# A change to a kernel

A Trainium2 kernel in raw Bass. Each change is traced through the code before it is run; then its result is given, and at the end why.

## The inputs

From the reference program:

~~~python
D_MODEL = 1024
BATCH = 1
SEQ = 1024
DEPTH = 2
GRID_W = 64
CTX_LEN = 256
ROPE_THETA = 10000.0
Q_BLOCK = 128
EPS = 1e-6
HALF_WIDTH = D_MODEL // 2
A_HEAD_DIM = 64
A_HEADS = HALF_WIDTH // A_HEAD_DIM
A_KV_HEADS = 2
A_WIDTH = A_HEADS * A_HEAD_DIM
A_KV_WIDTH = A_KV_HEADS * A_HEAD_DIM
B_HEAD_DIM = 128
B_HEADS = HALF_WIDTH // B_HEAD_DIM
B_WIDTH = B_HEADS * B_HEAD_DIM
B_CONV = 3
B_CHUNK = 128
IN_EVEN = A_WIDTH + 2 * A_KV_WIDTH + 4 * B_WIDTH + 4 * B_HEADS
MIX_EVEN = A_WIDTH + B_WIDTH
C_HEAD_DIM = 64
C_V_DIM = 2 * C_HEAD_DIM
C_HEADS = HALF_WIDTH // C_V_DIM
C_WIDTH = C_HEADS * C_V_DIM
D_HEADS = 4
D_Q_LORA = 256
D_KV_LORA = 128
D_NOPE = 64
D_ROPE = 32
D_V_DIM = HALF_WIDTH // D_HEADS
D_WIDTH = D_HEADS * D_V_DIM
IN_ODD = 3 * C_WIDTH + D_Q_LORA + D_KV_LORA + D_ROPE
MIX_ODD = C_WIDTH + D_WIDTH
N_EXPERTS = 32
N_GROUPS = 4
TOP_K = 2
D_EXPERT = 512
MOE_BLOCK = 128
kernel_name = "hybrid_gqa_mlstm_diffattn_mla_moe_prefix_dit"
~~~

The reference program's inputs, by name, type and shape:

~~~text
x: float32 [1, 1024, 1024]
c: float32 [1, 1024]
ctx: float32 [1, 256, 1024]
c_ctx: float32 [1024]
w_ada: float32 [2, 1024, 6144]
b_ada: float32 [2, 6144]
g_mix: float32 [2, 1024]
g_ffn: float32 [2, 1024]
e_w_in: float32 [1, 1024, 2832]
e_w_out: float32 [1, 1024, 1024]
e_g_q: float32 [1, 64]
e_g_k: float32 [1, 64]
e_conv_w: float32 [1, 3, 1024]
e_conv_b: float32 [1, 1024]
e_b_gates: float32 [1, 16]
e_g_h: float32 [1, 512]
o_w_in: float32 [1, 1024, 1952]
o_w_out: float32 [1, 1024, 1024]
o_g_qc: float32 [1, 64]
o_g_kc: float32 [1, 64]
o_lam: float32 [1, 4, 64]
o_g_sub: float32 [1, 128]
o_g_cq: float32 [1, 256]
o_w_uq: float32 [1, 256, 384]
o_g_ckv: float32 [1, 128]
o_w_ukv: float32 [1, 128, 768]
o_g_qd: float32 [1, 96]
o_g_kd: float32 [1, 96]
w_router: float32 [1024, 32]
b_router: float32 [32]
w1: float32 [2, 32, 1024, 512]
w3: float32 [2, 32, 1024, 512]
w2: float32 [2, 32, 512, 1024]
~~~

## The kernel

This version passes the check below. Parts that the changes do not touch are left out, as marked.

~~~python
# ... lines 1 to 3 stand in the diff
from concourse import mybir
F32 = mybir.dt.float32
I32 = mybir.dt.int32
U32 = mybir.dt.uint32
F32R = mybir.dt.float32r
ALU = mybir.AluOpType
ACT = mybir.ActivationFunctionType
AX = mybir.AxisListType
P = 128
D = 1024
KD = D // P
SEQ, CTX = 1024, 256
T = SEQ + CTX
# ... lines 17 to 22 left out
BH, BD = 4, 128
# ... lines 24 to 27 left out
DK = DN + DR
CW = CH * CV
IN_ODD = 3 * CW + DQL + DKL + DR
# ... lines 31 to 37 stand in the diff
        self.sem, self.base, self.k = nc.alloc_semaphore(name), 0, 0
    def up(self, k=1):
        self.k += k
        return self.sem, k
    def now(self):
        return self.sem, self.base + self.k
    def turn(self, i, per):
        if i is None:
            return
        self.start = self.base + self.k if not hasattr(self, "start") or self.start is None else self.start
        self.base, self.k, self.per = self.start + i * per, 0, per
    def turned(self, turns):
        assert self.k == self.per, (self.k, self.per)
        self.base, self.k, self.start = self.start + turns * self.per, 0, None
# ... lines 52 to 56 left out
    for _ in range(3):
# ... lines 58 to 72 left out
def modulation(nc, g, A, L):
    NB = 4
    NCH = 2 * 6 * D // 512
    RING, LOW_RING = 4, 2
    with nc.cleanup_on_exit():
        last = nc.alloc_sbuf_tensor("wa_last", [P, KD * 512], F32)
# ... lines 79 to 83 left out
        th = nc.alloc_sbuf_tensor("th", [P, 2 * KD], F32)
        cs = nc.alloc_sbuf_tensor("cs", [P, 2, KD], F32)
        cs4 = nc.alloc_sbuf_tensor("cs4", [P, 4, KD], F32R)
        hi = nc.alloc_sbuf_tensor("wa_hi", [P, RING, 512], F32R)
        lo = nc.alloc_sbuf_tensor("wa_lo", [P, LOW_RING, 512], F32R)
        both = nc.alloc_sbuf_tensor("mod_both", [P, 2, 4, 2], F32)
# ... lines 90 to 96 left out
        w_in = [nc.alloc_semaphore(f"w_in{b}") for b in range(NB)]
# ... lines 98 to 100 left out
        used, hi_ready, lo_ready = (nc.alloc_semaphore("mod_" + n) for n in ("used", "hi_ready", "lo_ready"))
# ... lines 102 to 130 left out
            def _(pool):
                pool.dma_start(g.x_dram[0:CTX, :], A["ctx"].rearrange("b t d -> (b t) d")).then_inc(x_copied, 16)
                pool.dma_start(g.x_dram[CTX:T, :], A["x"].rearrange("b t d -> (b t) d")).then_inc(x_copied, 16)
                pool.wait_ge(x_copied, 32)
# ... lines 135 to 244 left out
    for first, second, op, at in ((cos, sin, ALU.subtract, 0), (sin, cos, ALU.add, 1)):
# ... lines 246 to 251 left out
def walk_tiles(eng, tile, c=None, per=0):
# ... lines 253 to 265 left out
    first = isinstance(i, int) and i == 0 and h == 0
    return first, final, final and h == 1, (i, 0) if h else (i - 1, 1), (i + 1, 0) if h else (i, 1)
def modulation_of(g, layer, i, h, k):
    kind = 1 if isinstance(i, int) and i == 0 else 0
# ... lines 270 to 277 left out
        hT = nc.alloc_sbuf_tensor("hT", [P, 2, KD, P], F32)
        S = Shared()
        qk = nc.alloc_sbuf_tensor("qk", [P, QK], F32)
        S.sq = nc.alloc_sbuf_tensor("sq", [P, QK], F32)
        S.nrm = nc.alloc_sbuf_tensor("nrm", [P, QK], F32)
        qkr = S.sq
        S.ra = nc.alloc_sbuf_tensor("ra", [P, AH + AKV, AD // 2], F32)
        S.rb = nc.alloc_sbuf_tensor("rb", [P, AH + AKV, AD // 2], F32)
        vo = nc.alloc_sbuf_tensor("vo", [P, 2 * BW], F32)
        S.ss = nc.alloc_sbuf_tensor("hn_ss", [P, 16], F32)
        S.r = nc.alloc_sbuf_tensor("hn_r", [P, 16], F32)
        S.s1 = nc.alloc_sbuf_tensor("hn_s1", [P, 16], F32)
        S.s2 = nc.alloc_sbuf_tensor("hn_s2", [P, 16], F32)
# ... lines 291 to 294 left out
        def s(name):
            return nc.alloc_semaphore("ep_" + name)
        x_sq, xh_ready = s("x_sq"), s("xh_ready")
        x_in = [s("x_in0"), s("x_in1")]
        t_done, h_act, h_dve = s("t_done"), s("h_act"), s("h_dve")
# ... lines 300 to 307 left out
            def _(sp):
                for h in range(2):
                    sp.dma_start(x[:, h, :], g.x_dram[h * P:(h + 1) * P, :]).then_inc(x_in[h], 16)
                with sp.Fori(0, PAIRS - 1) as j:
                    for h in range(2):
                        sp.wait_ge(t_done, j * 4 + 2 * h + 2)
                        sp.dma_start(x[:, h, :], g.x_dram[bass.ds(j * 256 + (2 + h) * P, P), :]).then_inc(x_in[h], 16)
            @block.gpsimd
            def _(pool):
                pool.memset(zeros[:, :], 0.0).then_inc(zeroed, 1)
                pool.wait_ge(zeroed, 1)
                rows = g.y_dram.rearrange("(b p) d -> p b d", p=P)
                for half in range(2):
                    pool.dma_start(rows[:, :, half * 512:(half + 1) * 512],
                                   zeros[:, :].unsqueeze(1).to_broadcast([P, MAXB, 512])).then_inc(filled, 16)
                pool.wait_ge(filled, 32)
# ... lines 324 to 499 left out
    def s(name):
        return nc.alloc_semaphore("ml_" + name)
# ... lines 502 to 674 left out
                def own():
                    dve.wait_ge(*c.now())
# ... lines 677 to 809 left out
    def s(name):
        return nc.alloc_semaphore(tag + name)
# ... lines 812 to 816 left out
        ps_t = nc.alloc_psum_tensor(tag + "ps_t", [P, 512], F32)
# ... lines 818 to 820 left out
        mixed, t_done, t_out, o_done, o_out = s("mixed"), s("t_done"), s("t_out"), s("o_done"), s("o_out")
        def walk(eng, visit, start=None, own=None, per_job=0):
# ... lines 823 to 940 left out
                def own():
                    dve.wait_ge(*c.now())
# ... lines 943 to 994 left out
        self.turns, self.ntiles, self.scale, self.jobs, self.stage = turns, ntiles, scale, jobs, stage
# ... lines 996 to 1014 left out
        mm = pe.matmul(ps[:, k * P:(k + 1) * P], col[:, k:k + 1].to_broadcast([P, P]), g.ident, start=True, stop=True)
# ... lines 1016 to 1019 left out
    def s(name):
        return nc.alloc_semaphore(tag + name)
# ... lines 1022 to 1024 left out
    for _, kind in tiles:
        if kind not in kinds:
# ... lines 1027 to 1031 left out
        rows = nc.alloc_sbuf_tensor(tag + "rows", [P, NROW, D], F32)
# ... lines 1033 to 1047 left out
        w_in = [s(f"w_in{n}") for n in range(4)]
# ... lines 1049 to 1085 left out
                def own():
                    pool.wait_ge(*pc.now())
# ... lines 1088 to 1203 left out
                def own():
                    dve.wait_ge(*c.now())
# ... lines 1206 to 1250 left out
    M.heads, M.rows = BH, L.hb[:, :, :]
# ... lines 1252 to 1261 left out
    def s(name):
        return nc.alloc_semaphore("op_" + name)
# ... lines 1264 to 1266 left out
        hT = nc.alloc_sbuf_tensor("op_hT", [P, 2, KD, P], F32)
        qk = nc.alloc_sbuf_tensor("op_qk", [P, QK], F32)
        S = Shared()
        S.sq, S.nrm, gains = L.spare[:, 0:QK], L.spare[:, QK:2 * QK], L.spare[:, 2 * QK:3 * QK]
        gqk = gains.rearrange("p (n d) -> p n d", d=CD)
        qkr = S.sq
        S.ra = nc.alloc_sbuf_tensor("op_ra", [P, NH, CD // 2], F32)
        S.rb = nc.alloc_sbuf_tensor("op_rb", [P, NH, CD // 2], F32)
        S.ss = nc.alloc_sbuf_tensor("op_ss", [P, 16], F32)
        S.r = nc.alloc_sbuf_tensor("op_r", [P, 16], F32)
        S.s1 = nc.alloc_sbuf_tensor("op_s1", [P, 16], F32)
        S.s2 = nc.alloc_sbuf_tensor("op_s2", [P, 16], F32)
# ... lines 1279 to 1281 left out
        w_in, x_sq, xh_ready, g_in = s("w_in"), s("x_sq"), s("xh_ready"), s("g_in")
        x_in = [s("x_in0"), s("x_in1")]
        t_done, h_act, h_dve = s("t_done"), s("h_act"), s("h_dve")
# ... lines 1285 to 1289 left out
            def _(sp):
                for k in range(KD):
                    sp.dma_start(w[:, k, :], A["o_w_in"][0, k * P:(k + 1) * P, :]).then_inc(w_in, 16)
                for name, (at, width) in GO.items():
                    src = A[name].rearrange("a b d -> a (b d)") if name == "o_lam" else A[name]
                    sp.dma_start(L.go[:, at:at + width], src.partition_broadcast(P)).then_inc(g_in, 16)
                for h in range(2):
                    sp.dma_start(x[:, h, :], g.x_dram[h * P:(h + 1) * P, :]).then_inc(x_in[h], 16)
                with sp.Fori(0, PAIRS - 1) as j:
                    for h in range(2):
                        sp.wait_ge(t_done, j * 4 + 2 * h + 2)
                        sp.dma_start(x[:, h, :], g.x_dram[bass.ds(j * 256 + (2 + h) * P, P), :]).then_inc(x_in[h], 16)
# ... lines 1302 to 1445 left out
    def s(name):
        return nc.alloc_semaphore("ol_" + name)
# ... lines 1448 to 1455 left out
        S = Shared()
        S.sq, S.nrm = L.spare[:, 0:2 * NH * DK], L.spare[:, 2 * NH * DK:4 * NH * DK]
        S.ra = nc.alloc_sbuf_tensor("ol_ra", [P, NH, DR // 2], F32)
        S.rb = nc.alloc_sbuf_tensor("ol_rb", [P, NH, DR // 2], F32)
        S.ss, S.r, S.s1, S.s2 = (nc.alloc_sbuf_tensor("ol_" + n, [P, 2 * NT], F32) for n in ("ss", "r", "s1", "s2"))
        e12 = nc.alloc_sbuf_tensor("ol_e12", [P, 2], F32)
        ps_t = nc.alloc_psum_tensor("ol_ps_t", [P, 512], F32)
        ps_u = nc.alloc_psum_tensor("ol_ps_u", [P, 3, 512], F32)
        ps_x = nc.alloc_psum_tensor("ol_ps_x", [P, 2, 2, 512], F32)
        c = Count(nc, "ol_dve_step")
        w_in, lam_sum, lam_exp = s("w_in"), s("lam_sum"), s("lam_exp")
        zs_ready, t_done, t_out, u_done, u_act, u_dve = s("zs_ready"), s("t_done"), s("t_out"), s("u_done"), s("u_act"), s("u_dve")
        qk_ready, x_done, x_act, x_dve = s("qk_ready"), s("x_done"), s("x_act"), s("x_dve")
        def walk(eng, turn, c=None, per=0):
            with eng.Fori(0, PAIRS - 1) as i:
                if c:
                    c.turn(i, per)
                turn(i, False)
            if c:
                c.turned(PAIRS - 1)
            turn(PAIRS - 1, True)
        with nc.Block() as block:
            @block.sync
            def _(sp):
                sp.dma_start(wuq[:, :, :], A["o_w_uq"][0].rearrange("(k p) n -> p k n", p=P)).then_inc(w_in, 16)
                sp.dma_start(wukv[:, :], A["o_w_ukv"][0]).then_inc(w_in, 16)
# ... lines 1482 to 1546 left out
                def own():
                    dve.wait_ge(*c.now())
# ... lines 1549 to 1631 left out
def odd_mix(g, A, L):
    M = Shared()
# ... lines 1634 to 1636 left out
    M.heads, M.rows = CH, L.cat[:, :, 0:CW]
# ... lines 1638 to 1642 left out
def route(nc, g, A, layer, R, nt):
    tag = f"rt{layer}_"
    n, m = nt * NE, nt * NG
    def s(name):
        return nc.alloc_semaphore(tag + name)
    with nc.cleanup_on_exit():
        def sb(name, cols, dt=F32):
# ... lines 1650 to 1664 stand in the diff
        consts, tok_ready, assigned, counted, placed, cleared, scattered, listed = (
            s("consts"), s("tok_ready"), s("assigned"), s("counted"), s("placed"), s("cleared"), s("scattered"), s("listed"))
        def ge(ap):
            return ap[:, 0:n].rearrange("p (a e) -> p a e", e=PER)
        def te(ap):
            return ap[:, 0:n].rearrange("p (t e) -> p t e", e=NE)
        with nc.Block() as block:
            @block.gpsimd
# ... lines 1673 to 1679 stand in the diff
                pool.wait_ge(tok_ready, 1)
                pool.wait_ge(cleared, 16)
                pool.wait_ge(placed, 1)
                for k in range(2 * nt):
                    pool.indirect_dma_start(out=R.list_dram, out_offset=bass.IndirectOffsetOnAxis(slot_i[:, k:k + 1].bitcast(U32), 0),
# ... lines 1685 to 1697 stand in the diff
                pe.matmul(ps_a[:, 0:n], g.consts[:, 2 * P:3 * P], tmp[:, 0:n], start=True, stop=True)
                pe.matmul(ps_b[:, 0:n], g.ones, tmp[:, 0:n], start=True, stop=True).then_inc(counted, 1)
            @block.vector
            def _(dve):
                def own():
# ... lines 1703 to 1709 stand in the diff
                    dve.tensor_reduce(top2, src3, AX.X, ALU.max).then_inc(*c.up())
                    own()
                    dve.tensor_tensor(one3, src3, top2.unsqueeze(2).to_broadcast(wide), ALU.is_equal).then_inc(*c.up())
                    own()
                    key3 = key[:, 0:groups * count].rearrange("p (a e) -> p a e", e=count)
                    dve.tensor_tensor(key3, one3, down[:, PER - count:PER].unsqueeze(1).to_broadcast(wide), ALU.mult).then_inc(*c.up())
                    own()
                    dve.tensor_reduce(best[:, 0:groups], key3, AX.X, ALU.max).then_inc(*c.up())
                    own()
                    dve.tensor_tensor(one3, key3, best[:, 0:groups].unsqueeze(2).to_broadcast(wide), ALU.is_equal).then_inc(*c.up())
# ... lines 1720 to 1741 left out
                for k in range(2):
                    dve.tensor_tensor(R.gate[:, 0:nt, k], gs[:, k * nt:(k + 1) * nt], gs[:, 3 * nt:4 * nt], ALU.mult).then_inc(*c.up())
                dve.wait_ge(counted, 1)
                dve.tensor_tensor(key[:, 0:n], ps_a[:, 0:n], tmp[:, 0:n], ALU.subtract).then_inc(*c.up())
                dve.memset(sel[:, 0:NE], 0.0).then_inc(*c.up())
                for t in range(1, nt):
                    own()
                    dve.tensor_tensor(sel[:, t * NE:(t + 1) * NE], sel[:, (t - 1) * NE:t * NE], ps_b[:, (t - 1) * NE:t * NE], ALU.add).then_inc(*c.up())
# ... lines 1750 to 1777 stand in the diff
                    own()
                    dve.tensor_tensor(te(one), te(one), te(key), ALU.mult).then_inc(*c.up())
# ... lines 1780 to 1786 stand in the diff
                own()
# ... lines 1788 to 1942 stand in the diff
        return nc.alloc_semaphore(tag + name)
    with nc.cleanup_on_exit():
        kinds = sorted({sec[2] for sec in M.sections})
        rows = nc.alloc_sbuf_tensor(tag + "rows", [P, len(kinds), D], F32)
        x = nc.alloc_sbuf_tensor(tag + "x", [P, 4, D], F32)
        y = nc.alloc_sbuf_tensor(tag + "y", [P, 4, 2, D], F32)
        ps = nc.alloc_psum_tensor(tag + "ps", [P, 2, D], F32)
# ... lines 1950 to 1952 left out
        pairs = []
        for count, tile0, kind in M.sections:
            pairs += [(tile0 + 2 * j, kind) for j in range(count)]
        with nc.Block() as block:
            @block.sync
            def _(sp):
                for n, (tile, kind) in enumerate(pairs):
                    for h in range(2):
                        b, use = 2 * (n % 2) + h, n // 2
                        if use:
                            sp.wait_ge(x_st[b], 16 * use)
                        sp.dma_start(x[:, b, :], M.x_rows(tile + h)).then_inc(x_in[b], 16)
            @block.gpsimd
            def _(pool):
                for n, (tile, kind) in enumerate(pairs):
                    for h in range(2):
                        b = 2 * (n % 2) + h
                        if n > 1:
                            pool.wait_ge(x_new, 2 * (n - 2) + h + 1)
                        for k in range(2):
                            pool.indirect_dma_start(out=y[:, b, k, :], out_offset=None, in_=R.y_dram,
                                                    in_offset=bass.IndirectOffsetOnAxis(R.dest[:, 2 * (tile + h) + k:2 * (tile + h) + k + 1].bitcast(U32), 0)).then_inc(y_in[b], 16)
            @block.tensor
            def _(pe):
                for n, kind in enumerate(kinds):
                    broadcast_rows(pe, g, ps[:, n, :], g.mod[:, layer * 48 + V_G2 * KD:layer * 48 + V_G2 * KD + KD, kind], row_mm)
            @block.scalar
            def _(act):
                for n, (tile, kind) in enumerate(pairs):
                    for h in range(2):
                        b = 2 * (n % 2) + h
                        act.wait_ge(x_new, 2 * n + h + 1)
                        act.dma_start(R.final(tile + h), x[:, b, :]).then_inc(x_st[b], 16)
                for b in range(4):
                    act.wait_ge(x_st[b], 16 * len(pairs[b // 2::2]))
            @block.vector
            def _(dve):
                def own():
                    dve.wait_ge(*c.now())
# ... lines 1992 to 1995 left out
                for n, (tile, kind) in enumerate(pairs):
                    for h in range(2):
                        b, use = 2 * (n % 2) + h, n // 2
                        y0, y1 = y[:, b, 0, :], y[:, b, 1, :]
                        dve.wait_ge(y_in[b], 32 * (use + 1))
# ... lines 2001 to 2004 left out
                        dve.tensor_tensor(y0, y0, rows[:, kinds.index(kind), :], ALU.mult).then_inc(*c.up())
                        own()
                        dve.wait_ge(x_in[b], 16 * (use + 1))
# ... lines 2008 to 2027 stand in the diff
    g.x_dram = nc.dram_tensor("x_stream", (T, D), F32, kind="Internal").ap()
    g.consts = nc.alloc_sbuf_tensor("consts_sb", [P, NCONST], F32)
    g.ident = g.consts[:, 0:P]
    g.ones = g.consts[:, P:2 * P]
    g.cols = nc.alloc_sbuf_tensor("cols", [P, COLS_B], F32)
    g.mod = nc.alloc_sbuf_tensor("mod", [P, 96, 2], F32)
    g.gain = nc.alloc_sbuf_tensor("gain", [P, 2, 2, KD, 2], F32)
    g.rope = nc.alloc_sbuf_tensor("rope_sb", [P, NT, 96], F32)
    g.gbc = nc.alloc_sbuf_tensor("gbc", [P, GB_N], F32)
    g.broadcasts = [(n, g.gbc[:, GB[n][0]:GB[n][0] + GB[n][1]]) for n in GB]
    g.bc = {n: g.gbc[:, GB[n][0]:GB[n][0] + GB[n][1]] for n in GB}
# ... lines 2039 to 2045 stand in the diff
    with nc.cleanup_on_exit():
        L = Shared()
        L.qT = nc.alloc_sbuf_tensor("qT", [P, 4, T], F32)
        L.kT = nc.alloc_sbuf_tensor("kT", [P, T], F32)
        L.v = nc.alloc_sbuf_tensor("v", [P, NT, AKW], F32)
        L.gates = nc.alloc_sbuf_tensor("gates", [P, NT, 4 * BH], F32)
        L.zT = nc.alloc_sbuf_tensor("zT", [P, 8, T], F32)
        with nc.cleanup_on_exit():
            L.w = nc.alloc_sbuf_tensor("w", [P, KD, IN_EVEN], F32)
            L.w_in = nc.alloc_semaphore("e_w_in_loaded")
# ... lines 2056 to 2060 left out
        if only is None or 2 in only:
# ... lines 2062 to 2068 left out
        M = even_mix(g, A, L)
# ... lines 2070 to 2073 left out
    if upto in (5, 6, 7):
        return
    with nc.cleanup_on_exit():
# ... lines 2077 to 2102 left out
        M = odd_mix(g, A, L)
# ... lines 2104 to 2106 left out
    R.final = lambda t: out[0, t * P:(t + 1) * P, :]
    ffn(nc, g, A, 1, M, R, NTL, upto)
def places(vectors):
    at, out = 0, {}
# ... lines 2111 to 2122 left out
    consts = np.concatenate([np.eye(P, dtype=np.float32), np.ones((P, P), np.float32), upper, lower,
                             (upper - 1) * np.float32(BIG), (lower - 1) * np.float32(BIG)], axis=1)
# ... lines 2125 to 2133 left out
    return consts, np.concatenate(rope, axis=1).astype(np.float32)
# ... lines 2135 to 2141 left out
    consts, rope = constants()
# ... lines 2143 to 2152 left out
~~~

## The check

Each version is built for the chip and then run in the instruction-level simulator with its race detector on. The run must end, and the outputs must be finite and agree with the reference within bounds. A version can fail by a data race, a semaphore race, a deadlock, NaN or inf, wrong values, a read of memory that it has not written, or a refusal by the build. The simulator fills memory that was never written with NaN and refuses most reads of bytes that still belong to an earlier tile. The race detector takes semaphore waits and drains, with what follows from them, as order. Queue order serves between TensorE's matmuls and transposes, except in the row-tile case below; on another engine it does not order a compute instruction's write after an earlier compute instruction's read, whatever the distance. It also counts as data races, when nothing orders them, two engines on one PSUM bank and 32-partition quadrant, reads included; two matmuls from different row tiles of one tiling mode into one bank and quadrant; and two Pool instructions in which different Q7 cores both read or both write the same 16 partitions, the cores being counted from each operand's start partition. A wait on an engine's compute instruction covers its earlier compute instructions. Most reads of SBUF or PSUM bytes last written under another tensor's name are refused, padding included.

## Change 1, to the kernel above

~~~diff
--- before.py
+++ after.py
@@ -1,3 +1,4 @@
+import math
 from contextlib import ExitStack
 import numpy as np
 import concourse.bass as bass
@@ -31,7 +32,12 @@
 LAM_INIT = 0.8 - 0.6 * float(np.exp(-0.3))
 NE, NG, DE = 32, 4, 512
 PER = NE // NG
-MAXB = 2 * T // P + NE - 1
+HALF = P // 2
+NPAIR = NE // 2
+MAXB = 2 * T // HALF + NPAIR - 1
+LISTW = MAXB + 1
+RING = 16
+PER_PAIR = 12
 BIG = 1e30
 class Count:
     def __init__(self, nc, name):
@@ -1650,15 +1656,18 @@
             return nc.alloc_sbuf_tensor(tag + name, [P, cols], dt)
         sel, one1, one2, key, tmp = (sb(x, n) for x in ("sel", "one1", "one2", "key", "tmp"))
         m1, m2, top, best = (sb(x, m) for x in ("m1", "m2", "top", "best"))
-        down, number = sb("down", PER), sb("number", NE)
+        down = sb("down", PER)
         gs = sb("gs", 4 * nt)
         blocks, ends, ones_e = sb("blocks", NE), sb("ends", NE), sb("ones_e", NE)
         blk_i = sb("blk_i", NE, I32)
+        rounds, first, index = sb("rounds", NPAIR), sb("first", NPAIR), sb("index", NPAIR)
+        half = sb("half", NE)
         place, place_i, lo, hi = sb("place", 2 * nt), sb("place_i", 2 * nt, I32), sb("lo", 2 * nt, I32), sb("hi", 2 * nt, I32)
         lo_f, hi_f = sb("lo_f", 2 * nt), sb("hi_f", 2 * nt)
         slot_i = sb("slot_i", 2 * nt, I32)
+        rank_f, sixty_f = sb("rank_f", 2 * nt), sb("sixty_f", 2 * nt)
         tok = sb("tok", nt, I32)
-        zero = sb("zero", MAXB, I32)
+        zero = sb("zero", LISTW, I32)
         ps_a = nc.alloc_psum_tensor(tag + "ps_a", [P, 512], F32)
         ps_b = nc.alloc_psum_tensor(tag + "ps_b", [P, 512], F32)
         c = Count(nc, tag + "dve_step")
@@ -1673,7 +1682,9 @@
             def _(pool):
                 pool.iota(down[:, :], pattern=[[-1, PER]], base=PER, channel_multiplier=0,
                           allow_small_or_imprecise_dtypes=True).then_inc(consts, 1)
-                pool.iota(number[:, :], pattern=[[1, NE]], base=0, channel_multiplier=0,
+                pool.iota(index[:, :], pattern=[[1, NPAIR]], base=0, channel_multiplier=0,
+                          allow_small_or_imprecise_dtypes=True).then_inc(consts, 1)
+                pool.iota(half[:, :].rearrange("p (n h) -> p n h", h=2), pattern=[[0, NPAIR], [HALF, 2]], base=0, channel_multiplier=0,
                           allow_small_or_imprecise_dtypes=True).then_inc(consts, 1)
                 pool.memset(zero[:, :], 0).then_inc(consts, 1)
                 pool.iota(tok[:, :], pattern=[[P, nt]], base=0, channel_multiplier=1).then_inc(tok_ready, 1)
@@ -1685,13 +1696,15 @@
                                             in_=tok[:, k // 2:k // 2 + 1], in_offset=None).then_inc(scattered, 16)
             @block.sync
             def _(sp):
-                sp.wait_ge(consts, 3)
+                sp.wait_ge(consts, 4)
                 sp.dma_start(R.list_dram.rearrange("(p b) o -> p (b o)", p=P), zero[:, :]).then_inc(cleared, 16)
-                load_expert(sp, A, layer, R, 0, 0)
-                sp.wait_ge(scattered, 16 * 2 * nt)
-                sp.dma_start(R.list[:, :], R.list_dram.rearrange("(p b) o -> p (b o)", p=P)).then_inc(listed, 16)
-                load_expert(sp, A, layer, R, 1, 1)
-                sp.wait_ge(listed, 16)
+                for q in range(RING):
+                    load_chunk(sp, A, layer, R, 2 * (q // PER_PAIR), q // PER_PAIR, q % PER_PAIR)
+            @block.scalar
+            def _(act):
+                act.wait_ge(scattered, 16 * 2 * nt)
+                act.dma_start(R.list[:, :], R.list_dram.rearrange("(p b) o -> p (b o)", p=P)).then_inc(listed, 16)
+                act.wait_ge(listed, 16)
             @block.tensor
             def _(pe):
                 pe.wait_ge(assigned, 1)
@@ -1703,7 +1716,7 @@
                     dve.wait_ge(*c.now())
                 dve.memset(ones_e[:, :], 1.0).then_inc(*c.up())
                 dve.tensor_tensor(te(sel), R.scores[:, 0:nt, :], g.bc["b_router"].unsqueeze(1).to_broadcast([P, nt, NE]), ALU.add).then_inc(*c.up())
-                dve.wait_ge(consts, 3)
+                dve.wait_ge(consts, 4)
                 def first_of(src3, top2, one3, count, groups):
                     wide = [P, groups, count]
                     own()
@@ -1750,28 +1763,31 @@
                 own()
                 dve.tensor_tensor(blocks[:, :], sel[:, n - NE:n], ps_b[:, n - NE:n], ALU.add).then_inc(*c.up())
                 own()
-                dve.tensor_scalar(blk_i[:, :], blocks[:, :], float(P - 1), None, ALU.add).then_inc(*c.up())
-                own()
-                dve.tensor_scalar(blk_i[:, :], blk_i[:, :], 7, None, ALU.logical_shift_right).then_inc(*c.up())
-                own()
-                dve.tensor_scalar(blocks[:, :], blk_i[:, :], 1.0, None, ALU.max).then_inc(*c.up())
-                own()
-                dve.tensor_tensor_scan(ends[:, :], ones_e[:, :], blocks[:, :], 0.0, ALU.mult, ALU.add).then_inc(*c.up())
-                own()
-                dve.tensor_tensor(ends[:, :], ends[:, :], blocks[:, :], ALU.subtract).then_inc(*c.up())
-                own()
-                dve.tensor_tensor(number[:, :], ends[:, :], number[:, :], ALU.subtract).then_inc(*c.up())
-                own()
-                dve.scalar_tensor_tensor(out=number[:, :], in0=number[:, :], scalar=16.0, in1=blocks[:, :], op0=ALU.mult, op1=ALU.add).then_inc(*c.up())
-                own()
-                dve.tensor_scalar(number[:, :], number[:, :], -1.0, None, ALU.add).then_inc(*c.up())
-                own()
-                pairs = number[:, :].rearrange("p (n h) -> p n h", h=2)
-                dve.scalar_tensor_tensor(out=R.table[:, :].unsqueeze(2), in0=pairs[:, :, 1:2], scalar=512.0, in1=pairs[:, :, 0:1],
-                                         op0=ALU.mult, op1=ALU.add).then_inc(*c.up())
+                dve.tensor_scalar(blk_i[:, :], blocks[:, :], float(HALF - 1), None, ALU.add).then_inc(*c.up())
+                own()
+                dve.tensor_scalar(blk_i[:, :], blk_i[:, :], 6, None, ALU.logical_shift_right).then_inc(*c.up())
+                own()
+                dve.tensor_copy(blocks[:, :], blk_i[:, :]).then_inc(*c.up())
+                own()
+                dve.tensor_reduce(rounds[:, :], blocks[:, :].rearrange("p (n h) -> p n h", h=2), AX.X, ALU.max).then_inc(*c.up())
+                own()
+                dve.tensor_scalar(rounds[:, :], rounds[:, :], 1.0, None, ALU.max).then_inc(*c.up())
+                own()
+                dve.tensor_tensor_scan(ends[:, 0:NPAIR], ones_e[:, 0:NPAIR], rounds[:, :], 0.0, ALU.mult, ALU.add).then_inc(*c.up())
+                own()
+                dve.tensor_tensor(first[:, :], ends[:, 0:NPAIR], rounds[:, :], ALU.subtract).then_inc(*c.up())
+                own()
+                dve.tensor_tensor(index[:, :], first[:, :], index[:, :], ALU.subtract).then_inc(*c.up())
+                own()
+                dve.scalar_tensor_tensor(out=index[:, :], in0=index[:, :], scalar=32.0, in1=rounds[:, :], op0=ALU.mult, op1=ALU.add).then_inc(*c.up())
+                own()
+                dve.tensor_scalar(R.table[:, 0:NPAIR], index[:, :], -1.0, None, ALU.add).then_inc(*c.up())
+                dve.tensor_copy(R.table[:, NPAIR:NPAIR + 1], ends[:, NPAIR - 1:NPAIR]).then_inc(*c.up())
                 dve.tensor_tensor(key[:, 0:n], key[:, 0:n], sel[:, 0:n], ALU.add).then_inc(*c.up())
-                own()
-                dve.scalar_tensor_tensor(out=te(key), in0=ends[:, :].unsqueeze(1).to_broadcast([P, nt, NE]), scalar=float(P), in1=te(key),
+                dve.scalar_tensor_tensor(out=blocks[:, :].rearrange("p (n h) -> p n h", h=2), in0=first[:, :].unsqueeze(2).to_broadcast([P, NPAIR, 2]),
+                                         scalar=float(P), in1=half[:, :].rearrange("p (n h) -> p n h", h=2), op0=ALU.mult, op1=ALU.add).then_inc(*c.up())
+                own()
+                dve.scalar_tensor_tensor(out=te(key), in0=blocks[:, :].unsqueeze(1).to_broadcast([P, nt, NE]), scalar=2048.0, in1=te(key),
                                          op0=ALU.mult, op1=ALU.add).then_inc(*c.up())
                 pl = place[:, :].rearrange("p (t k) -> p t k", k=2)
                 for k, one in enumerate((one1, one2)):
@@ -1780,7 +1796,19 @@
                     own()
                     dve.tensor_reduce(pl[:, :, k], te(one), AX.X, ALU.add).then_inc(*c.up())
                 own()
-                dve.tensor_copy(R.dest[:, 0:2 * nt], place[:, :]).then_inc(*c.up())
+                dve.tensor_copy(place_i[:, :], place[:, :]).then_inc(*c.up())
+                own()
+                dve.tensor_scalar(lo[:, :], place_i[:, :], 2047, None, ALU.bitwise_and).then_inc(*c.up())
+                dve.tensor_scalar(hi[:, :], place_i[:, :], 11, None, ALU.logical_shift_right).then_inc(*c.up())
+                own()
+                dve.tensor_copy(rank_f[:, :], lo[:, :]).then_inc(*c.up())
+                dve.tensor_scalar(lo[:, :], lo[:, :], 6, None, ALU.logical_shift_right).then_inc(*c.up())
+                dve.tensor_copy(hi_f[:, :], hi[:, :]).then_inc(*c.up())
+                own()
+                dve.tensor_copy(sixty_f[:, :], lo[:, :]).then_inc(*c.up())
+                dve.tensor_tensor(rank_f[:, :], rank_f[:, :], hi_f[:, :], ALU.add).then_inc(*c.up())
+                own()
+                dve.scalar_tensor_tensor(out=R.dest[:, 0:2 * nt], in0=sixty_f[:, :], scalar=float(HALF), in1=rank_f[:, :], op0=ALU.mult, op1=ALU.add).then_inc(*c.up())
                 own()
                 dve.tensor_scalar(lo[:, :], R.dest[:, 0:2 * nt], P - 1, None, ALU.bitwise_and).then_inc(*c.up())
                 dve.tensor_scalar(hi[:, :], R.dest[:, 0:2 * nt], 7, None, ALU.logical_shift_right).then_inc(*c.up())
@@ -1788,155 +1816,199 @@
                 dve.tensor_copy(lo_f[:, :], lo[:, :]).then_inc(*c.up())
                 dve.tensor_copy(hi_f[:, :], hi[:, :]).then_inc(*c.up())
                 own()
-                dve.scalar_tensor_tensor(out=slot_i[:, :], in0=lo_f[:, :], scalar=float(MAXB), in1=hi_f[:, :], op0=ALU.mult, op1=ALU.add).then_inc(*c.up())
+                dve.scalar_tensor_tensor(out=slot_i[:, :], in0=lo_f[:, :], scalar=float(LISTW), in1=hi_f[:, :], op0=ALU.mult, op1=ALU.add).then_inc(*c.up())
                 own()
                 dve.sem_inc(placed, 1)
-def load_expert(sp, A, layer, R, e, h):
-    for dst, name in ((R.w1, "w1"), (R.w3, "w3")):
-        sp.dma_start(dst[:, h, :, :], A[name][layer, bass.ds(e, 1), :, :].rearrange("o (k p) n -> p (o k) n", p=P)).then_inc(R.w13_in[h], 16)
-    sp.dma_start(R.w2[:, h, :, :], A["w2"][layer, bass.ds(e, 1), :, :].rearrange("o (k p) n -> p (o k) n", p=P)).then_inc(R.w2_in[h], 16)
-def split_entry(nc, entry, h):
-    one = entry // 512 if h else entry % 512
-    return nc.s_assert_within(one // 16, 0, MAXB - NE, skip_runtime_bounds_check_because="MAXB blocks at most, one each for NE experts"), one % 16
+def load_chunk(sp, A, layer, R, e, u, c):
+    slot = (u * PER_PAIR + c) % RING
+    for h in range(2):
+        if c < 8:
+            f, name, kh = c // 4, ("w1", "w3")[c // 2 % 2], c % 2
+            src = A[name][layer, bass.ds(e + h, 1), kh * 512:(kh + 1) * 512, f * 256:(f + 1) * 256].rearrange("o (k p) n -> p (o k) n", p=P)
+            dst = R.w[:, slot, h, :].rearrange("p (k n) -> p k n", n=256)
+        else:
+            src = A["w2"][layer, bass.ds(e + h, 1), (c - 8) * P:(c - 7) * P, :].rearrange("o p n -> p (o n)")
+            dst = R.w[:, slot, h, :]
+        sp.dma_start(dst, src).then_inc(R.w_in[slot], 16)
 def experts(nc, g, A, layer, R):
     tag = f"ex{layer}_"
-    KE = DE // P
+    TURN = RING // math.gcd(RING, PER_PAIR)
+    USES = TURN * PER_PAIR // RING
     def s(name):
         return nc.alloc_semaphore(tag + name)
     with nc.cleanup_on_exit():
-        w1, w3, w2, w13_in, w2_in = R.w1, R.w3, R.w2, R.w13_in, R.w2_in
-        idx = nc.alloc_sbuf_tensor(tag + "idx", [P, 3], I32)
-        xg = nc.alloc_sbuf_tensor(tag + "xg", [P, 3, D], F32)
-        xT = nc.alloc_sbuf_tensor(tag + "xT", [P, 3, KD, P], F32)
-        th = nc.alloc_sbuf_tensor(tag + "th", [P, 2, P], F32)
-        hT = nc.alloc_sbuf_tensor(tag + "hT", [P, 3, KE, P], F32)
-        y = nc.alloc_sbuf_tensor(tag + "y", [P, 3, D], F32)
-        ps_x = nc.alloc_psum_tensor(tag + "ps_x", [P, 2, 512], F32)
-        ps_h = nc.alloc_psum_tensor(tag + "ps_h", [P, 4, 512], F32)
+        idx = nc.alloc_sbuf_tensor(tag + "idx", [P, 1], I32)
+        xg = nc.alloc_sbuf_tensor(tag + "xg", [P, D], F32)
+        xT = nc.alloc_sbuf_tensor(tag + "xT", [P, KD, P], F32)
+        th = nc.alloc_sbuf_tensor(tag + "th", [P, 2, 256], F32)
+        hr = nc.alloc_sbuf_tensor(tag + "hr", [P, 2, 256], F32)
+        hT = nc.alloc_sbuf_tensor(tag + "hT", [P, 4, P], F32)
+        y = nc.alloc_sbuf_tensor(tag + "y", [P, D], F32)
+        ps_h = nc.alloc_psum_tensor(tag + "ps_h", [P, 2, 2, 512], F32)
+        ps_x = nc.alloc_psum_tensor(tag + "ps_x", [P, 512], F32)
+        ps_t = nc.alloc_psum_tensor(tag + "ps_t", [P, 512], F32)
         ps_y = nc.alloc_psum_tensor(tag + "ps_y", [P, 2, 512], F32)
         w_used, written = s("w_used"), s("written")
-        idx_done, idx_seen, gathered = s("idx_done"), s("idx_seen"), [s("gathered0"), s("gathered1"), s("gathered2")]
-        t_done, x_act, x_dve, h_done, th_done, th_used, h_ready = (s("t_done"), s("x_act"), s("x_dve"), s("h_done"),
-                                                                  s("th_done"), s("th_used"), s("h_ready"))
-        y_done, y_act, y_dve, y_st = s("y_done"), s("y_act"), s("y_dve"), [s("y_st0"), s("y_st1"), s("y_st2")]
-        def walk(eng, block_of, expert_end=None):
-            with eng.Fori(0, NE // 2) as i:
-                entry = eng.value_load(R.table[0:1, bass.ds(i, 1)], min_val=0, max_val=512 * 512 - 1)
-                for h in range(2):
-                    e = i * 2 + h
-                    before, more = split_entry(nc, entry, h)
-                    first = before + e
-                    block_of(i, e, h, h, first, 2, i)
-                    with eng.If(more > 0):
-                        with eng.Fori(0, more) as b:
-                            gb = nc.s_assert_within(first + b + 1, 1, MAXB - 1, skip_runtime_bounds_check_because="the experts have MAXB blocks at most")
-                            block_of(i, e, h, 2, gb, 1, before + b)
-                    if expert_end:
-                        expert_end(i, e, h)
+        idx_done, idx_seen, gathered, x_turned, x_act, x_dve = s("idx_done"), s("idx_seen"), s("gathered"), s("x_turned"), s("x_act"), s("x_dve")
+        gate_done, up_done, th_done, th_used, h_ready, h_turned, hT_ready = (
+            s("gate_done"), s("up_done"), s("th_done"), s("th_used"), s("h_ready"), s("h_turned"), s("hT_ready"))
+        y_done, y_act, y_dve, y_st = s("y_done"), s("y_act"), s("y_dve"), s("y_st")
+        def total_rounds(eng):
+            return eng.value_load(R.table[0:1, NPAIR:NPAIR + 1], min_val=NPAIR, max_val=MAXB)
         with nc.Block() as block:
             @block.sync
             def _(sp):
-                with sp.Fori(1, NE // 2) as i:
-                    for h in range(2):
-                        sp.wait_ge(w_used, i * 2 + h + 1)
-                        load_expert(sp, A, layer, R, i * 2 + h, h)
+                def pair(i, u):
+                    for c in range(PER_PAIR):
+                        q = u * PER_PAIR + c
+                        if isinstance(i, int) and i == 0 and q < RING:
+                            continue
+                        sp.wait_ge(w_used, i * (TURN * PER_PAIR) + (q + 1 - RING))
+                        load_chunk(sp, A, layer, R, (i * TURN + u) * 2, u, c)
+                for u in range(TURN):
+                    pair(0, u)
+                with sp.Fori(1, NPAIR // TURN) as i:
+                    for u in range(TURN):
+                        pair(i, u)
             @block.gpsimd
             def _(pool):
-                def block_of(i, e, h, b3, gb, lag, use):
-                    pool.wait_ge(t_done, gb * 2 + (2 if lag == 2 else 4))
-                    pool.tensor_copy(idx[:, b3:b3 + 1], R.list[:, bass.ds(gb, 1)]).then_inc(idx_done, 1)
+                def gather(gb):
+                    pool.tensor_copy(idx[:, 0:1], R.list[:, bass.ds(gb, 1)]).then_inc(idx_done, 1)
                     pool.wait_ge(idx_done, gb + 1)
                     pool.sem_inc(idx_seen, 1)
-                    pool.indirect_dma_start(out=xg[:, b3, :], out_offset=None, in_=R.f_dram,
-                                            in_offset=bass.IndirectOffsetOnAxis(idx[:, b3:b3 + 1].bitcast(U32), 0)).then_inc(gathered[b3], 16)
-                walk(pool, block_of)
+                    pool.indirect_dma_start(out=xg[:, :], out_offset=None, in_=R.f_dram,
+                                            in_offset=bass.IndirectOffsetOnAxis(idx[:, 0:1].bitcast(U32), 0)).then_inc(gathered, 16)
+                gather(0)
+                total = total_rounds(pool)
+                with pool.Fori(0, total) as gb:
+                    pool.wait_ge(x_turned, gb * 2 + 2)
+                    gather(nc.s_assert_within(gb + 1, 1, MAXB, skip_runtime_bounds_check_because="a round more than there are, which nothing reads"))
+                pool.wait_ge(gathered, total * 16 + 16)
+                pool.sem_inc(idx_seen, 1)
             @block.tensor
             def _(pe):
-                pe.sem_inc(t_done, 4)
-                pe.sem_inc(w_used, 2)
-                def block_of(i, e, h, b3, gb, lag, use):
-                    pe.wait_ge(gathered[b3], use * 16 + 16)
+                pe.sem_inc(x_dve, 1)
+                pe.sem_inc(y_act, 1)
+                pe.sem_inc(y_dve, 1)
+                def turn_x(gb, half):
+                    if half == 0:
+                        pe.wait_ge(gathered, gb * 16 + 16)
+                        pe.wait_ge(x_dve, gb + 1)
+                    else:
+                        pe.wait_ge(x_act, gb + 1)
+                    for k in range(4):
+                        mm = pe.transpose(ps_x[:, k * P:(k + 1) * P], xg[:, (4 * half + k) * P:(4 * half + k + 1) * P], g.ident)
+                    mm.then_inc(x_turned, 1)
+                def turn_h(gb, f):
+                    pe.wait_ge(h_ready, gb * 2 + f + 1)
+                    for k in range(2):
+                        mm = pe.transpose(ps_t[:, (2 * f + k) * P:(2 * f + k + 1) * P], hr[:, f, k * P:(k + 1) * P], g.ident)
+                    mm.then_inc(h_turned, 1)
+                def round_of(i, u, gb, last):
+                    def take(c):
+                        q = u * PER_PAIR + c
+                        pe.wait_ge(R.w_in[q % RING], i * (USES * 32) + (q // RING + 1) * 32)
+                    def used(mm):
+                        if last:
+                            mm.then_inc(w_used, 1)
                     pe.wait_ge(x_act, gb + 1)
-                    pe.wait_ge(x_dve, gb + 1)
-                    for half in range(2):
-                        for k in range(4 * half, 4 * half + 4):
-                            mm = pe.transpose(ps_x[:, half, (k % 4) * P:(k % 4) * P + P], xg[:, b3, k * P:(k + 1) * P], g.ident)
-                        mm.then_inc(t_done, 1)
-                    if b3 < 2:
-                        pe.wait_ge(w13_in[h], i * 32 + 32)
-                    pe.wait_ge(x_act, gb + 2)
-                    for f in range(KE):
-                        pe.wait_ge(h_ready, gb * 4 + f + 1)
-                        for n, w in enumerate((w1, w3)):
-                            for k in range(KD):
-                                if f == 0 and n == 0 and k == 4:
-                                    pe.wait_ge(x_dve, gb + 2)
-                                mm = pe.matmul(ps_h[:, f, n * P:(n + 1) * P], w[:, h, k, f * P:(f + 1) * P], xT[:, b3, k, :],
-                                               start=k == 0, stop=k == KD - 1)
-                        mm.then_inc(h_done, 1)
-                    if b3 < 2:
-                        pe.wait_ge(w2_in[h], i * 16 + 16)
+                    for f in range(2):
+                        for w in range(2):
+                            for kh in range(2):
+                                c = f * 4 + w * 2 + kh
+                                take(c)
+                                for k4 in range(4):
+                                    k = 4 * kh + k4
+                                    if f == 0 and w == 0 and k == 4:
+                                        pe.wait_ge(x_dve, gb + 2)
+                                    for h in range(2):
+                                        rows = slice(h * HALF, (h + 1) * HALF)
+                                        mm = pe.matmul(ps_h[rows, f, w, 0:256], xT[:, k, rows], R.w[:, (u * PER_PAIR + c) % RING, h, k4 * 256:(k4 + 1) * 256],
+                                                       start=k == 0, stop=k == KD - 1)
+                                        if k4 == 0 and h == 0 and c:
+                                            used(mm)
+                            mm.then_inc((gate_done, up_done)[w], 1)
+                            if f == 1 and w == 0:
+                                turn_h(gb, 0)
+                    turn_x(gb + 1, 0)
                     pe.wait_ge(y_act, gb + 1)
                     pe.wait_ge(y_dve, gb + 1)
-                    for half in range(2):
-                        for k in range(KE):
-                            if half == 0:
-                                pe.wait_ge(h_ready, gb * 4 + 5 + k)
-                            mm = pe.matmul(ps_y[:, half, :], hT[:, b3, k, :], w2[:, h, k, half * 512:(half + 1) * 512],
-                                           start=k == 0, stop=k == KE - 1)
-                        mm.then_inc(y_done, 1)
-                def expert_end(i, e, h):
-                    pe.matmul(ps_h[:, 0, 0:P], g.ident, g.ident, start=True, stop=True).then_inc(w_used, 1)
-                walk(pe, block_of, expert_end)
+                    for k in range(4):
+                        take(8 + k)
+                        if k == 0:
+                            pe.wait_ge(hT_ready, gb * 2 + 1)
+                        if k == 2:
+                            pe.wait_ge(hT_ready, gb * 2 + 2)
+                        for half in range(2):
+                            for h in range(2):
+                                rows = slice(h * HALF, (h + 1) * HALF)
+                                mm = pe.matmul(ps_y[rows, half, :], hT[:, k, rows], R.w[:, (u * PER_PAIR + 8 + k) % RING, h, half * 512:(half + 1) * 512],
+                                               start=k == 0, stop=k == 3)
+                                if half == 0 and h == 0:
+                                    used(mm)
+                            if k == 3:
+                                mm.then_inc(y_done, 1)
+                        if k == 0:
+                            turn_h(gb, 1)
+                        if k == 1:
+                            turn_x(gb + 1, 1)
+                    if last:
+                        pe.matmul(ps_t[0:1, 0:1], g.ident[:, 0:1], g.ident[:, 0:1], start=True, stop=True).then_inc(w_used, 1)
+                turn_x(0, 0)
+                turn_x(0, 1)
+                with pe.Fori(0, NPAIR // TURN) as i:
+                    for u in range(TURN):
+                        entry = pe.value_load(R.table[0:1, bass.ds(i * TURN + u, 1)], min_val=0, max_val=32 * 64 - 1)
+                        before = nc.s_assert_within(entry // 32, 0, MAXB - NPAIR, skip_runtime_bounds_check_because="MAXB rounds at most, one each for the pairs")
+                        more = entry % 32
+                        start = before + (i * TURN + u)
+                        with pe.If(more > 0):
+                            with pe.Fori(0, more) as b:
+                                round_of(i, u, nc.s_assert_within(start + b, 0, MAXB - 1, skip_runtime_bounds_check_because="MAXB rounds at most"), False)
+                        round_of(i, u, nc.s_assert_within(start + more, 0, MAXB - 1, skip_runtime_bounds_check_because="MAXB rounds at most"), True)
             @block.scalar
             def _(act):
-                act.sem_inc(x_act, 1)
-                act.sem_inc(y_act, 1)
-                def block_of(i, e, h, b3, gb, lag, use):
-                    act.wait_ge(t_done, gb * 2 + 5)
-                    act.wait_ge(y_done, gb * 2 + (2 if lag == 2 else 4))
-                    act.copy(xT[:, b3, 0:4, :], ps_x[:, 0, :].rearrange("p (k t) -> p k t", t=P)).then_inc(x_act, 1)
-                    for f in range(KE):
-                        act.wait_ge(h_done, gb * 4 + f + 1)
-                        act.wait_ge(th_used, gb * 4 + f + 1)
-                        act.activation(th[:, f % 2, :], ps_h[:, f, 0:P], ACT.Tanh, scale=0.5).then_inc(th_done, 1)
-                    act.wait_ge(y_done, gb * 2 + 5)
-                    act.wait_ge(y_st[b3], use * 16 + 16)
-                    act.copy(y[:, b3, 0:512], ps_y[:, 0, :]).then_inc(y_act, 1)
+                act.sem_inc(th_used, 2)
+                act.sem_inc(y_st, 16)
+                def copy_x(gb):
+                    act.wait_ge(x_turned, gb * 2 + 1)
+                    act.copy(xT[:, 0:4, :], ps_x[:, :].rearrange("p (k t) -> p k t", t=P)).then_inc(x_act, 1)
+                copy_x(0)
+                total = total_rounds(act)
+                with act.Fori(0, total) as gb:
+                    for f in range(2):
+                        act.wait_ge(gate_done, gb * 2 + f + 1)
+                        act.wait_ge(th_used, gb * 2 + f + 1)
+                        act.activation(th[:, f, :], ps_h[:, f, 0, 0:256], ACT.Tanh, scale=0.5).then_inc(th_done, 1)
+                    copy_x(gb + 1)
+                    act.wait_ge(y_done, gb * 2 + 1)
+                    act.wait_ge(y_st, gb * 16 + 16)
+                    act.copy(y[:, 0:512], ps_y[:, 0, :]).then_inc(y_act, 1)
                     act.wait_ge(y_act, gb + 2)
                     act.wait_ge(y_dve, gb + 2)
-                    act.dma_start(R.y_dram[bass.ds(gb * P, P), :], y[:, b3, :]).then_inc(y_st[b3], 16)
-                for b in range(3):
-                    act.sem_inc(y_st[b], 16)
-                walk(act, block_of)
-                entry = act.value_load(R.table[0:1, NE // 2 - 1:NE // 2], min_val=0, max_val=512 * 512 - 1)
-                before, more = split_entry(nc, entry, 1)
-                for b in range(2):
-                    act.wait_ge(y_st[b], 16 + 16 * (NE // 2))
-                act.wait_ge(y_st[2], (before + more) * 16 + 16)
+                    act.dma_start(R.y_dram[bass.ds(gb * P, P), :], y[:, :]).then_inc(y_st, 16)
+                act.wait_ge(y_st, total * 16 + 16)
                 act.sem_inc(written, 1)
             @block.vector
             def _(dve):
-                dve.sem_inc(x_dve, 1)
-                dve.sem_inc(y_dve, 1)
-                dve.sem_inc(th_used, 2)
-                dve.sem_inc(h_ready, 4)
-                dve.sem_inc(y_done, 4)
-                def block_of(i, e, h, b3, gb, lag, use):
-                    dve.wait_ge(t_done, gb * 2 + 6)
-                    dve.wait_ge(y_done, gb * 2 + (2 if lag == 2 else 4))
-                    dve.tensor_copy(xT[:, b3, 4:8, :], ps_x[:, 1, :].rearrange("p (k t) -> p k t", t=P)).then_inc(x_dve, 1)
-                    for f in range(KE):
-                        dve.wait_ge(th_done, gb * 4 + f + 1)
-                        dve.scalar_tensor_tensor(out=hT[:, b3, f, :], in0=th[:, f % 2, :], scalar=1.0, in1=ps_h[:, f, 0:P],
-                                                 op0=ALU.add, op1=ALU.mult).then_inc(th_used, 1)
-                        dve.wait_ge(th_used, gb * 4 + f + 3)
-                        dve.scalar_tensor_tensor(out=hT[:, b3, f, :], in0=hT[:, b3, f, :], scalar=0.5, in1=ps_h[:, f, P:2 * P],
-                                                 op0=ALU.mult, op1=ALU.mult).then_inc(h_ready, 1)
-                    dve.wait_ge(y_done, gb * 2 + 6)
-                    dve.wait_ge(y_st[b3], use * 16 + 16)
-                    dve.tensor_copy(y[:, b3, 512:1024], ps_y[:, 1, :]).then_inc(y_dve, 1)
-                walk(dve, block_of)
+                def copy_x(gb):
+                    dve.wait_ge(x_turned, gb * 2 + 2)
+                    dve.tensor_copy(xT[:, 4:8, :], ps_x[:, :].rearrange("p (k t) -> p k t", t=P)).then_inc(x_dve, 1)
+                copy_x(0)
+                total = total_rounds(dve)
+                with dve.Fori(0, total) as gb:
+                    for f in range(2):
+                        dve.wait_ge(th_done, gb * 2 + f + 1)
+                        dve.scalar_tensor_tensor(out=hr[:, f, :], in0=th[:, f, :], scalar=1.0, in1=ps_h[:, f, 0, 0:256], op0=ALU.add, op1=ALU.mult).then_inc(th_used, 1)
+                        dve.wait_ge(th_used, gb * 2 + f + 3)
+                        dve.wait_ge(up_done, gb * 2 + f + 1)
+                        dve.scalar_tensor_tensor(out=hr[:, f, :], in0=hr[:, f, :], scalar=0.5, in1=ps_h[:, f, 1, 0:256], op0=ALU.mult, op1=ALU.mult).then_inc(h_ready, 1)
+                        dve.wait_ge(h_turned, gb * 2 + f + 1)
+                        dve.tensor_copy(hT[:, 2 * f:2 * f + 2, :], ps_t[:, f * 256:(f + 1) * 256].rearrange("p (k t) -> p k t", t=P)).then_inc(hT_ready, 1)
+                    copy_x(gb + 1)
+                    dve.wait_ge(y_done, gb * 2 + 2)
+                    dve.wait_ge(y_st, gb * 16 + 16)
+                    dve.tensor_copy(y[:, 512:1024], ps_y[:, 1, :]).then_inc(y_dve, 1)
 def combine(nc, g, A, layer, M, R):
     tag = f"cb{layer}_"
     def s(name):
@@ -2008,20 +2080,19 @@
                         dve.tensor_tensor(x[:, b, :], x[:, b, :], y0, ALU.add).then_inc(x_new, 1)
 def ffn(nc, g, A, layer, M, R, nt, upto):
     with nc.cleanup_on_exit():
-        R.list = nc.alloc_sbuf_tensor(f"list{layer}", [P, MAXB], I32)
-        R.table = nc.alloc_sbuf_tensor(f"table{layer}", [P, NE // 2], I32)
         R.dest = nc.alloc_sbuf_tensor(f"dest{layer}", [P, 2 * NT], I32)
         R.gate = nc.alloc_sbuf_tensor(f"gate{layer}", [P, NT, 2], F32)
-        R.w1 = nc.alloc_sbuf_tensor(f"w1_{layer}", [P, 2, KD, DE], F32)
-        R.w3 = nc.alloc_sbuf_tensor(f"w3_{layer}", [P, 2, KD, DE], F32)
-        R.w2 = nc.alloc_sbuf_tensor(f"w2_{layer}", [P, 2, DE // P, D], F32)
-        R.w13_in, R.w2_in = ([nc.alloc_semaphore(f"{n}_in{h}_{layer}") for h in range(2)] for n in ("w13", "w2"))
-        route(nc, g, A, layer, R, nt)
-        if upto == 5:
-            return
-        experts(nc, g, A, layer, R)
-        if upto == 6:
-            return
+        with nc.cleanup_on_exit():
+            R.list = nc.alloc_sbuf_tensor(f"list{layer}", [P, LISTW], I32)
+            R.table = nc.alloc_sbuf_tensor(f"table{layer}", [P, NPAIR + 1], I32)
+            R.w = nc.alloc_sbuf_tensor(f"w_ring{layer}", [P, RING, 2, 1024], F32)
+            R.w_in = [nc.alloc_semaphore(f"w_in{q}_{layer}") for q in range(RING)]
+            route(nc, g, A, layer, R, nt)
+            if upto == 5:
+                return
+            experts(nc, g, A, layer, R)
+            if upto == 6:
+                return
         combine(nc, g, A, layer, M, R)
 def build(nc, A, out, upto=99, only=None):
     g = Shared()
@@ -2039,7 +2110,7 @@
     g.vo_dram = nc.dram_tensor("vo_dram", (T, 2 * BW), F32, kind="Internal").ap()
     R = Shared()
     R.f_dram = nc.dram_tensor("f_dram", (T, D), F32, kind="Internal").ap()
-    R.list_dram = nc.dram_tensor("list_dram", (P * MAXB, 1), I32, kind="Internal").ap()
+    R.list_dram = nc.dram_tensor("list_dram", (P * LISTW, 1), I32, kind="Internal").ap()
     g.y_dram = R.y_dram = nc.dram_tensor("y_dram", (P * MAXB, D), F32, kind="Internal").ap()
     R.final = lambda t: g.x_dram[t * P:(t + 1) * P, :]
     R.scores = nc.alloc_sbuf_tensor("scores", [P, NT, NE], F32)
~~~

### Trace

1. The diff in order, without judgement.
 - Constants: HALF 64, NPAIR 16, MAXB 2·1280/64+15 = 55, LISTW 56, RING 16, PER_PAIR 12.
 - Route buffers: `number` goes. `rounds`, `first`, `index`, `half`, `rank_f` and `sixty_f` come, and `zero` becomes 56 wide.
 - Pool: iotas for `index` and `half`; `consts` now reaches 4.
 - Sync: the first 16 weight chunks. Scalar: the list load.
 - Vector: new pair-round arithmetic on `blocks`, `ends`, `first`, `index`, `R.table` and `key`, then a new decode through `place_i`, `lo`, `hi`, `rank_f`, `sixty_f` and `R.dest`.
 - `load_chunk` replaces `load_expert`. `experts` is rewritten with single buffers, 64-row halves, `w_used` and 16 `w_in` semaphores.
 - `ffn` scopes the ring; `list_dram` becomes P·56.

2. Does every `consts` increment have a match? The producers are `down`, `index`, `half` and `zero`, which makes 4. Both waits ask for 4. `half` is [P, 16, 2] with steps 0 and 64, so its values are 0, 64, 0, 64. This agrees.

3. Does the round arithmetic fit? Rounds per pair are at most 20, since one expert has at most 1280 tokens and 1280/64 = 20. That is under 32. `(first - index)*32 + rounds - 1` has first-index at most 39, so it is at most 39·32+19 = 1267, under the declared 2047. Total rounds are at most 40+15 = 55 = MAXB. Both counts agree with the declared bounds.

4. Is the packed key exact? `blocks = first*128 + half` is at most 54·128+64 = 6976. Times 2048 plus a rank of 1279 gives about 14.29 million, below 2^24 = 16.78 million, where the Trainium skill's VectorE page puts the end of exact integers. For rank 70, first 3, half 64: base 448, `lo` 70, sixty 1, and dest = 64+70+448 = 582 = 3·128+64+128+6. That is round 4, row 64+6, as required.

5. Ordering in the pair-round section. `blocks` is read by the `tensor_reduce`, with several `own()` calls before the `scalar_tensor_tensor` that overwrites it. `first` is written, then owned, before `index` and before the `blocks` write. `R.table` at two disjoint ranges and `key` need nothing between them. The `own()` before the key multiply covers both `blocks` and `key`. This section is clean.

6. Ordering in the decode. After `place_i` and an `own()`, `lo` and `hi` are written, then `own()` again. Next stand, with nothing between them:
 `dve.tensor_copy(rank_f[:, :], lo[:, :]).then_inc(*c.up())`
 `dve.tensor_scalar(lo[:, :], lo[:, :], 6, None, ALU.logical_shift_right).then_inc(*c.up())`
 The copy reads all 2·nt columns of `lo`; the shift writes the same bytes. Does any wait order the copy's read before that write? Suppose the count is N at the preceding `own()`. The copy raises it to N+1, and the shift issues without waiting for N+1. The next `own()` comes after the `hi_f` copy, too late. The check states that queue order on an engine other than TensorE does not order a write after an earlier read, at any distance. This pair is unordered on every run, in both layers.

7. Does a different instruction close it indirectly? No foreign semaphore is waited on by Vector between the two, and no drain stands there. The shift's overlap with its own input is one instruction and harmless; the copy's read is the one left open.

8. The remainder of the decode: `sixty_f`, the `rank_f` add, `R.dest`, and the later `lo` and `hi` rewrites from `R.dest` each stand behind an `own()`. No second place of this kind appears.

9. Ring counts. TURN = 16/4 = 4 and USES = 3. Chunk q waits for `w_used` ≥ q-15; q = 16 waits for 1, given at chunk 1's first matmul, which follows chunk 0's last. Each pair gives 7 (c = 1..7) + 4 (k = 0..3) + 1 (the dummy) = 12. `w_in` gets 2·16 = 32 per use, and slot 0's second use (q = 16) asks for 64. In turn i = 1 it starts from 96. Balanced, and the whole value is awaited each time.

10. Could x turning deadlock or race? `turn_x(0,0)` needs `x_dve` ≥ 1, seeded by PE. `turn_x(0,1)` needs `x_act` ≥ 1, from the first Scalar copy, so Scalar is out of the `ps_x` bank. Round 0 needs `x_dve` ≥ 2. `turn_x(gb+1,0)` follows round gb's gate and up matmuls, so Scalar's `xT` overwrite is covered. The last round gathers index total ≤ 55 from a list 56 wide, whose spare column is zero.

11. Hidden side: `turn_h(gb,1)` in bank `ps_t` follows `hT_ready` ≥ 2gb+1. The dummy in `ps_t` follows 2gb+2, waited for at k = 2. Next-round `ps_h` writes follow the same wait. `th` is protected by `th_used` with 2 seeded: round 1, f = 0 asks for 3, which the Vector's first use gives. `y` is protected by `y_st` at gb·16+16. These close.

12. Hardware rules and space. The 64-row outputs start at partitions 0 and 64 with K = 128, so both halves use one row tile and separate column tiles. `start` clears only the written quadrants by the Trainium skill's PSUM page, so the two interleaved groups do not disturb each other. PSUM in `experts` is 4+1+1+2 = 8 banks, as before. The ring is 128 KiB against 96 KiB of weights, while the expert buffers shrink from 43 KiB to 18 KiB and `combine` now allocates after the ring is freed. The full sum needs left-out lines, but the growth there is small.

13. Weighing. The one fault found is the write of `lo` in the shift right after the `rank_f` copy reads it, without `own()` between. It is certain on every schedule under the stated race rule and stands in `route`, before any expert round. No build refusal or deadlock is seen ahead of it. The forecast is a data race in SBUF on `lo`.

Verdict before the run: it fails with a data race (chance of passing: 6 in 100).

### Result

The version passed the check. It also gave the right result on a Trainium2 chip.

## Why change 1 passed

A near version failed with a data race:

~~~text
PsumBankConflict: PSUM bank conflict (core 0): DVE READ(ex0_ps_x) and the earlier PE WRITE(ex0_ps_x) both use PSUM bank 4, partitions 0-31, and nothing orders them: the earlier instruction is PE instruction #4258 and engine DVE is only synchronized with PE instructions through #4249.
Prior Instruction I-9729 :  PE Matmult out=[dt.float32@ex0_ps_x_set:[[512, 1], [1, 1]]] in=[dt.float32@consts_sb_set:[[768, 128], [1, 1]], dt.float32@consts_sb_set:[[768, 128], [1, 1]]] start_tensor_calc=True stop_tensor_calc=True tile_size=(128, 32) tile_position=(0, 0)  update:S[ex0_w_used]++1
[cut]
~~~

From that version to this one:

~~~diff
--- before.py
+++ after.py
@@ -1954,5 +1954,5 @@
                             turn_x(gb + 1, 1)
                     if last:
-                        pe.matmul(ps_x[0:1, 0:1], g.ident[:, 0:1], g.ident[:, 0:1], start=True, stop=True).then_inc(w_used, 1)
+                        pe.matmul(ps_t[0:1, 0:1], g.ident[:, 0:1], g.ident[:, 0:1], start=True, stop=True).then_inc(w_used, 1)
                 turn_x(0, 0)
                 turn_x(0, 1)
~~~

The easiest place to break is the dummy matmul that ends a pair. In the near version it wrote `ps_x[0:1, 0:1]`. Vector's `copy_x(gb + 1)` waits only for `x_turned`, whose last increment comes from `turn_x(gb + 1, 1)` at k = 1. After it PE issues four matmuls for k = 2, four for k = 3, then the dummy: nine instructions, #4250 to #4258, which fits the message: Vector is synchronized only through #4249, the last transpose. So the dummy could write bank 4, partitions 0-31, during Vector's read. The deciding rule, from the check and the Trainium skill's PSUM page, is that two engines on one bank and quadrant need an order.

Here the dummy writes `ps_t`. Its last reader is Vector's `hT` copy for f = 1, which raises `hT_ready` to 2gb+2. PE waits for that at `if k == 2:`, before the dummy. The next Vector read of `ps_t` waits on `h_turned` from a later PE transpose, which covers the dummy.

The accused `lo` pair also ran without a report. No printed message says why. On the chip the skill describes Vector's queue as strict FIFO, and the copy reads `lo` ahead of an in-place shift, so the read likely stays ahead of the write.

The trace in hindsight. Step 6 went wrong. It quoted `dve.tensor_copy(rank_f[:, :], lo[:, :])` followed by the shift of `lo` in place, rightly saw no `own()` between them, and called a race certain from the check's sentence about a write after an earlier read. The run reported none. That the sentence applies to a same-engine pair whose second instruction itself reads the same bytes was assumed. Nothing printed settles how the checker treats that pair, so near certainty was too much; the strict FIFO of the Vector queue, which the trace never weighed, spoke for the chip at least.

Step 11 did reach the risky place: the dummy in `ps_t` after `hT_ready` 2gb+2. It gave this one clause, did not ask why `ps_x` would fail, and step 13 left it out of the weighing. The other counts hold: 55 rounds, keys up to 14,288,127, 12 `w_used` increments per pair, 96 for slot 0 after one turn.

To carry over. When an extra matmul is added only to signal a semaphore, check which engine may still be reading its PSUM bank and whether PE has already waited for that reader; a wait by the reader on an earlier PE instruction does not cover the later one.
